# A change to a kernel

A Trainium2 kernel in Tile. Each change is traced through the code before it is run; then its result is given, and at the end why.

## The inputs

From the reference program:

~~~python
D_MODEL = 1024
BATCH = 1
SEQ = 1024
DEPTH = 1
ATT_HEAD_DIM = 64
ATT_HEADS = (D_MODEL // 2) // ATT_HEAD_DIM
ATT_W = ATT_HEADS * ATT_HEAD_DIM
IDX_HEADS = 4
IDX_DIM = 64
TOPK_MAX = 256
Q_BLOCK = 128
HG_KDIM = 128
HG_VDIM = 128
HG_HEADS = (D_MODEL // 2) // HG_VDIM
HG_W = HG_HEADS * HG_VDIM
HG_CHUNK = 64
MIX_W = ATT_W + HG_W
D_FF = 4 * D_MODEL
ROPE_THETA = 10000.0
ALPHA = (2.0 * DEPTH) ** 0.25
BETA = (8.0 * DEPTH) ** -0.25
LN_EPS = 1e-5
RMS_EPS = 1e-6
SPLIT_SIZES = (ATT_W, ATT_W, ATT_W,
               IDX_HEADS * IDX_DIM, IDX_DIM, IDX_HEADS,
               HG_HEADS * HG_KDIM, HG_HEADS * HG_KDIM,
               HG_W, HG_W)
N_IN_COLS = sum(SPLIT_SIZES)
kernel_name = "hymba_dsa_hgrn2_deepnorm"
_drawn_inputs = setup_inputs
def setup_inputs(seed: int = 0) -> dict:
    key = jax.random.key(seed)
    ks = jax.random.split(key, 12)
    f32 = jnp.float32
    x = jax.random.normal(ks[0], (BATCH, SEQ, D_MODEL), f32)
    w_in = jax.random.normal(ks[1], (DEPTH, D_MODEL, N_IN_COLS), f32) * D_MODEL ** -0.5
    w_o = jax.random.normal(ks[2], (DEPTH, MIX_W, D_MODEL), f32) * (MIX_W ** -0.5 * BETA)
    lb_logits = jax.random.normal(ks[3], (DEPTH + 1, HG_HEADS, HG_KDIM), f32) * 0.5
    hg_norm_g = 1.0 + 0.02 * jax.random.normal(ks[4], (DEPTH, HG_HEADS, HG_VDIM), f32)
    ln1_g = 1.0 + 0.02 * jax.random.normal(ks[5], (DEPTH, D_MODEL), f32)
    ln1_b = 0.02 * jax.random.normal(ks[6], (DEPTH, D_MODEL), f32)
    w_up = jax.random.normal(ks[7], (DEPTH, D_MODEL, D_FF), f32) * D_MODEL ** -0.5
    w_down = jax.random.normal(ks[8], (DEPTH, D_FF, D_MODEL), f32) * (D_FF ** -0.5 * BETA)
    ln2_g = 1.0 + 0.02 * jax.random.normal(ks[9], (DEPTH, D_MODEL), f32)
    ln2_b = 0.02 * jax.random.normal(ks[10], (DEPTH, D_MODEL), f32)
    return {"x": x, "w_in": w_in, "w_o": w_o, "lb_logits": lb_logits, "hg_norm_g": hg_norm_g,
            "ln1_g": ln1_g, "ln1_b": ln1_b, "w_up": w_up, "w_down": w_down,
            "ln2_g": ln2_g, "ln2_b": ln2_b}
def setup_inputs(seed=0):
    import zlib
    import numpy as np
    out = dict(_drawn_inputs(seed))
    spreads = {}
    factors = {}
    for name, (base, spread) in spreads.items():
        noise = np.random.default_rng([zlib.crc32(name.encode()), seed]).standard_normal(out[name].shape)
        drawn = base * np.exp(spread * noise) if base else spread * noise
        out[name] = __import__('jax').numpy.asarray(drawn.astype(out[name].dtype))
    for name, factor in factors.items():
        out[name] = (out[name] * factor).astype(out[name].dtype)
    return out
~~~

## The kernel

This version passes the check below.

~~~python
from contextlib import ExitStack
import concourse.bass as bass
import concourse.tile as tile
from concourse import mybir
from concourse._compat import with_exitstack
F32 = mybir.dt.float32
F32R = mybir.dt.float32r
I32 = mybir.dt.int32
U8 = mybir.dt.uint8
I8 = mybir.dt.int8
F16 = mybir.dt.float16
AF = mybir.ActivationFunctionType
OP = mybir.AluOpType
AX = mybir.AxisListType
PSUM = bass.MemoryType.PSUM
DRAM = bass.MemoryType.DRAM
S = 1024
DM = 1024
P = 128
NT = S // P
NK = DM // P
H = 8
HD = 64
IH = 4
GH = 4
DFF = 4096
TOPK = 256
ALPHA = 2.0 ** 0.25
LN_EPS = 1e-5
RMS_EPS = 1e-6
NEG = -1.0e30
OUTCAST = -1.0e38
HUGE = 3.0e38
CQ, CK, CV, CI, CHQ, CHF, CHI, CHG = 0, 512, 1024, 1536, 1860, 2372, 2884, 3396
NI = 324
TC = {"schedule_with_timeline_sim": True}
@with_exitstack
def layer(ctx, tc, x, w_in, w_o, lb_logits, hg_norm_g, ln1_g, ln1_b, w_up, w_down, ln2_g, ln2_b,
          rope_tab, turn_tab, ident_c, causal_c, level_c, block_c, out, probe=None):
    nc = tc.nc
    PE, ACT, DVE, POOL = nc.tensor, nc.scalar, nc.vector, nc.gpsimd
    def dma(dst, src):
        return nc.sync.dma_start(dst, src)
    def rows(ap, c0, c1, k0, nk):
        return ap[k0 * P:(k0 + nk) * P, c0:c1].rearrange("(a p) n -> p a n", p=P)
    def spread(ap, n):
        return bass.AP(tensor=ap.tensor, offset=ap.offset, ap=[[0, P], [1, n]])
    w_in, w_o, w_up, w_down, x = w_in[0], w_o[0], w_up[0], w_down[0], x[0]
    out = out[0]
    base = ctx.enter_context(tc.tile_pool(name="base", bufs=1))
    psum = ctx.enter_context(tc.tile_pool(name="psum", bufs=1, space=PSUM))
    dram = ctx.enter_context(tc.tile_pool(name="dram", bufs=1, space=DRAM))
    def bank(tag, bufs, shape=(P, 512), name="ps"):
        return psum.tile(list(shape), F32, name=name, tag=tag, bufs=bufs)
    def mm_bank(shape=(P, 512)):
        return bank("mm", 4, shape)
    def tr_bank(shape=(P, 4, P)):
        return bank("tr", 2, shape)
    def ou_bank(shape=(P, 512)):
        return bank("ou", 2, shape)
    ident = base.tile([P, P], F32, name="ident")
    dma(ident, ident_c)
    def xt_tile():
        return base.tile([P, 4, NK, P], F32R, name="xt", tag="xt", bufs=4)
    def split_out(hi, lo, src, eng=None):
        first = ACT.activation(hi, src, AF.Copy)
        (eng or DVE).tensor_tensor(lo, src, hi.bitcast(F32), op=OP.subtract)
        return first
    def behind(a, b):
        tc.add_manual_dep(a.ins, b.ins.name, mybir.DependencyInfo(
            mybir.DependencyClass.Sync, mybir.DependencyReason.DATA), reason="order of the work")
    lo_count = [0]
    def weight(srcs, shape, pool_every=2, after=None, halves=False, pool=None):
        raw = (pool or base).tile([P] + shape, F32, name="wraw", tag="wraw", bufs=4 if pool else 2)
        off = 0
        for s in srcs:
            n = s.shape[-1]
            if len(shape) == 2:
                dma(raw[:, :, off:off + n], s)
            else:
                dma(raw[:, off:off + n], s)
            off += n
        w = base.tile([P, 2] + shape, F32R, name="w", tag="w", bufs=5)
        lo_count[0] += 1
        eng = POOL if pool_every and lo_count[0] % pool_every == 0 else DVE
        if halves:
            for a in range(shape[0]):
                hi, lo = [w[:, i, a].rearrange("p (x h d) -> p x h d", x=2, d=32) for i in range(2)]
                split_out(hi, lo, raw[:, a].rearrange("p (h x d) -> p x h d", x=2, d=32), eng)
            return w
        hi = split_out(w[:, 0], w[:, 1], raw, eng)
        if after is not None:
            behind(hi, after)
        return w
    def mm3(ps, ah, al, bh, bl, first, last):
        PE.matmul(ps, ah, bh, start=first, stop=False)
        PE.matmul(ps, ah, bl, start=False, stop=False)
        PE.matmul(ps, al, bh, start=False, stop=last)
    XH = [xt_tile(), xt_tile()]
    XL = [xt_tile(), xt_tile()]
    es_s = ctx.enter_context(ExitStack())
    s_pool = es_s.enter_context(tc.tile_pool(name="s_pool", bufs=1, reuse_waits="tile"))
    score = [s_pool.tile([P, P * (3 + j)], F32, name=f"score{j}") for j in range(6)]
    causal = s_pool.tile([P, 2 * P], F32, name="causal")
    es_t = ctx.enter_context(ExitStack())
    tk = es_t.enter_context(tc.tile_pool(name="tk", bufs=1, reuse_waits="tile"))
    es_a0 = ctx.enter_context(ExitStack())
    a0 = es_a0.enter_context(tc.tile_pool(name="a0", bufs=1, reuse_waits="tile"))
    cs = a0.tile([P, NT, 3, 32], F32, name="cs")
    es_x = ctx.enter_context(ExitStack())
    xp = es_x.enter_context(tc.tile_pool(name="xp", bufs=1, reuse_waits="tile", side="right"))
    es_k = ctx.enter_context(ExitStack())
    def turn_x(t):
        xn = xp.tile([P, DM], F32, name="xn", bufs=5)
        dma(xn, x[t * P:(t + 1) * P, :])
        for g in range(2):
            ps = tr_bank()
            for i in range(4):
                PE.transpose(ps[:, i], xn[:, (4 * g + i) * P:(4 * g + i + 1) * P], ident)
            split_out(XH[t // 4][:, t % 4, 4 * g:4 * g + 4, :], XL[t // 4][:, t % 4, 4 * g:4 * g + 4, :], ps)
    def in_weights(segs, pool_every=1, pool=None):
        n = sum(b - a for a, b in segs)
        return [weight([rows(w_in, a, b, 2 * kp, 2) for a, b in segs], [2, n], pool_every, pool=pool) for kp in range(4)]
    def natural(segs, evac, ws=None):
        n = sum(b - a for a, b in segs)
        ws = ws or in_weights(segs)
        for pr in range(4):
            ps = [mm_bank((P, n)) for _ in range(2)]
            for k in range(NK):
                w = ws[k // 2]
                for i in range(2):
                    t = 2 * pr + i
                    mm3(ps[i], XH[t // 4][:, t % 4, k, :], XL[t // 4][:, t % 4, k, :],
                        w[:, 0, k % 2, :], w[:, 1, k % 2, :], k == 0, k == NK - 1)
            for i in range(2):
                evac(2 * pr + i, ps[i])
            yield
    def turned(c0, dst):
        ws = [weight([rows(w_in, c0, c0 + 512, 2 * kp, 2)], [2, 512], 1, halves=True) for kp in range(4)]
        for g in range(2):
            for i in range(2):
                ps = [mm_bank() for _ in range(2)]
                for k in range(NK):
                    w = ws[k // 2]
                    for b in range(2):
                        sl = slice((2 * b + g) * P, (2 * b + g + 1) * P)
                        mm3(ps[b].rearrange("p (t n) -> p t n", t=4), w[:, 0, k % 2, sl], w[:, 1, k % 2, sl],
                            XH[i][:, :, k, :], XL[i][:, :, k, :], k == 0, k == NK - 1)
                n = slice(i * 512, (i + 1) * 512)
                for b in range(2):
                    u = kq.tile([P, 512], F32, name="ru", bufs=2)
                    v = kq.tile([P, 512], F32, name="rv", bufs=2)
                    DVE.tensor_tensor(u, ps[b], tab[:, 0, n], op=OP.mult)
                    DVE.tensor_tensor(v, ps[1 - b], tab[:, 1, n], op=OP.mult)
                    POOL.tensor_tensor(u, u, v, op=OP.add if b else OP.subtract)
                    parts = kq.tile([P, 2, 512], F32R, name="rparts", bufs=2)
                    split_out(parts[:, 0], parts[:, 1], u)
                    for j in range(2):
                        dma(dst[j, 4 * g:4 * g + 4, b, :, n], parts[:, j].bitcast(F32))
                yield
    def transposed(segs, evac):
        ws = [weight([rows(w_in, a, b, 2 * kp, 2) for a, b in segs], [2, 512], 1) for kp in range(4)]
        for c in range(4):
            ps = [mm_bank() for _ in range(2)]
            for k in range(NK):
                w = ws[k // 2]
                sl = slice(c * P, (c + 1) * P)
                for i in range(2):
                    mm3(ps[i].rearrange("p (t n) -> p t n", t=4), w[:, 0, k % 2, sl], w[:, 1, k % 2, sl],
                        XH[i][:, :, k, :], XL[i][:, :, k, :], k == 0, k == NK - 1)
            for i in range(2):
                evac(c, i, ps[i])
            yield
    first, irs = [], {}
    iqs = ikh = ikl = iw = None
    def idx_evac(t, ps):
        nonlocal iqs, ikh, ikl, iw
        pv = ps[:, :320].rearrange("p (h b d) -> p h b d", h=5, b=2)
        t1 = a0.tile([P, 5, 2, 32], F32, name="rope1", bufs=2)
        t2 = a0.tile([P, 5, 2, 32], F32, name="rope2", bufs=2)
        DVE.tensor_tensor(t1, pv, cs[:, t, 0:1, :].unsqueeze(1).to_broadcast([P, 5, 2, 32]), op=OP.mult)
        for b in range(2):
            DVE.tensor_tensor(t2[:, :, b, :], pv[:, :, 1 - b, :], cs[:, t, 1 + b:2 + b, :].to_broadcast([P, 5, 32]),
                              op=OP.mult)
        if t == 0:
            iqs = a0.tile([P, IH, 768], F32R, name="iqs")
            ikh = a0.tile([P, S], F32R, name="ikh")
            ikl = a0.tile([P, S], F32R, name="ikl")
            iw = a0.tile([P, NT, IH], F32, name="iw")
        rr = a0.tile([P, 5, 2, HD], F32, name="ir", bufs=4)
        for i, eng in enumerate((DVE, POOL)):
            eng.tensor_tensor(rr[:, :, i].rearrange("p h (b d) -> p h b d", b=2), t1, t2, op=OP.add)
        rr = rr.rearrange("p h i d -> p h (i d)")
        first.append(ACT.activation(iw[:, t, :], ps[:, 320:324], AF.Copy, scale=0.0625))
        irs[t] = rr
    def turn_idx(t):
        rr, sl = irs.pop(t), slice(t * P, (t + 1) * P)
        tp = tr_bank((P, P))
        PE.transpose(tp, rr[:, 4], ident)
        split_out(ikh[:, sl], ikl[:, sl], tp)
        if t >= 2:
            sq = slice((t - 2) * P, (t - 1) * P)
            tp = tr_bank()
            for h in range(IH):
                PE.transpose(tp[:, h], rr[:, h], ident)
            ACT.activation(iqs[:, :, sq], tp, AF.Copy)
            DVE.tensor_tensor(iqs[64:, :, sq], tp[64:], iqs[64:, :, sq].bitcast(F32), op=OP.subtract)
    turn_x(0)
    turn_x(1)
    ws = in_weights([(CI, CI + NI)], 2, xp)
    dma(cs, rope_tab)
    ig = natural([(CI, CI + NI)], idx_evac, ws)
    for pr in range(4):
        if pr < 3:
            turn_x(2 * pr + 2)
            turn_x(2 * pr + 3)
        next(ig)
        if pr:
            turn_idx(2 * pr - 2)
            turn_idx(2 * pr - 1)
    es_x.close()
    kq = es_k.enter_context(tc.tile_pool(name="kq", bufs=1, reuse_waits="tile", side="right"))
    tab = kq.tile([P, 2, S], F32, name="tab")
    behind(dma(tab, turn_tab), first[5])
    behind(dma(causal, causal_c), first[7])
    def logits():
        turn_idx(6)
        turn_idx(7)
        for j in range(6):
            t = j + 2
            W = P * (t + 1)
            for h in range(IH):
                for c0 in range(0, W, 512):
                    n = min(512, W - c0)
                    ps = ou_bank()
                    PE.matmul(ps[:, :n], iqs[:, h, j * P:(j + 1) * P], ikh[:, c0:c0 + n], start=True, stop=False)
                    PE.matmul(ps[:, :n], iqs[:, h, j * P:(j + 1) * P], ikl[:, c0:c0 + n], start=False, stop=True)
                    sl = slice(c0, c0 + n)
                    r = kq.tile([P, 512], F32, name="relu", bufs=2)
                    ACT.activation(r[:, :n], ps[:, :n], AF.Relu)
                    if h == 0:
                        DVE.tensor_scalar(score[j][:, sl], r[:, :n], iw[:, t, h:h + 1], None, op0=OP.mult)
                    else:
                        DVE.scalar_tensor_tensor(score[j][:, sl], r[:, :n], iw[:, t, h:h + 1], score[j][:, sl],
                                                 op0=OP.mult, op1=OP.add)
                yield
            POOL.affine_select(score[j][:, t * P:], score[j][:, t * P:], pattern=[[-1, P]], compare_op=OP.is_ge,
                               fill=OUTCAST, base=0, channel_multiplier=1)
    qd = dram.tile([2, H, 2, 32, S], F32, name="qd")
    kd = dram.tile([2, H, 2, 32, S], F32, name="kd")
    vd = dram.tile([S, 512], F32, name="vd")
    NB = 4
    junk = tk.tile([P, S], U8, name="junk")
    equal = tk.tile([P, S], F16, name="equal")
    pos = tk.tile([P, S], F16, name="pos")
    thr = tk.tile([P, 6], F32, name="thr")
    rest = tk.tile([P, 6], F32, name="rest")
    wide = [P * (3 + j) for j in range(6)]
    def reach(j, at, op, res):
        DVE.tensor_scalar(junk[:, :wide[j]], score[j], at, 0.0, op0=op, op1=OP.add, accum_out=res)
    def topk_counts():
        cnt = tk.tile([P, NB], F32, name="cnt")
        cand = tk.tile([P, NB], I32, name="cand")
        acc = tk.tile([P, NB], I32, name="acc")
        cur = thr[:, :NB].bitcast(I32)
        for j in range(NB):
            reach(j, 0.0, OP.is_ge, cnt[:, j:j + 1])
        DVE.tensor_scalar(cur, cnt, float(TOPK), -1.0, op0=OP.is_lt, op1=OP.mult)
        yield
        for b in range(30, -1, -1):
            DVE.tensor_scalar(cand, cur, 1 << b, None, op0=OP.bitwise_xor)
            for j in range(NB):
                reach(j, cand[:, j:j + 1].bitcast(F32), OP.is_ge, cnt[:, j:j + 1])
            DVE.tensor_scalar(acc, cnt, float(TOPK), None, op0=OP.is_ge)
            DVE.copy_predicated(cur, acc, cand)
            yield
    def topk_signs():
        n = 6 - NB
        sjunk = tk.tile([P, S], I8, name="sjunk")
        cnt = tk.tile([P, n], F32, name="scnt")
        cand = tk.tile([P, n], I32, name="scand")
        cur = tk.tile([P, n], I32, name="scur")
        acc = tk.tile([P, n], I32, name="sacc")
        need = tk.tile([P, n], F32, name="need")
        for j in range(n):
            DVE.memset(need[:, j:j + 1], float(2 * TOPK - wide[NB + j]))
        def signs(bias):
            for j in range(n):
                ACT.activation(sjunk[:, :wide[NB + j]], score[NB + j], AF.Sign,
                               bias=0.0 if bias is None else bias[:, j:j + 1], scale=1.0,
                               accum_out=cnt[:, j:j + 1])
        signs(None)
        DVE.tensor_tensor(cnt, cnt, need, op=OP.is_lt)
        DVE.tensor_scalar(cur, cnt, -1.0, None, op0=OP.mult)
        DVE.tensor_scalar(cur, cur, -(1 << 31), None, op0=OP.bitwise_xor)
        yield
        for b in range(30, -1, -1):
            DVE.tensor_scalar(cand, cur, 1 << b, None, op0=OP.bitwise_xor)
            signs(cand.bitcast(F32))
            DVE.tensor_tensor(acc, cnt, need, op=OP.is_ge)
            DVE.copy_predicated(cur, acc, cand)
            yield
        t = thr[:, NB:]
        DVE.tensor_scalar(t.bitcast(I32), cur, -(1 << 31), None, op0=OP.bitwise_xor)
        least = tk.tile([P, n], F32, name="least")
        for j in range(n):
            w = wide[NB + j]
            reach(NB + j, t[:, j:j + 1], OP.is_gt, cnt[:, j:j + 1])
            for c in range(0, w, 512):
                hide = tk.tile([P, 512], F32, name="hide")[:, :min(512, w - c)]
                sc = score[NB + j][:, c:min(w, c + 512)]
                DVE.tensor_scalar(hide, sc, t[:, j:j + 1], HUGE, op0=OP.is_le, op1=OP.mult)
                DVE.tensor_tensor_reduce(hide, hide, sc, 1.0, least[:, j:j + 1] if c else HUGE, op0=OP.add,
                                         op1=OP.min, accum_out=least[:, j:j + 1])
            yield
        DVE.tensor_scalar(acc, cnt, float(TOPK), None, op0=OP.is_ge)
        DVE.copy_predicated(t, acc, least)
        yield
    def select(js):
        for j in js:
            w = wide[j]
            reach(j, thr[:, j:j + 1], OP.is_gt, rest[:, j:j + 1])
            DVE.tensor_scalar(rest[:, j:j + 1], rest[:, j:j + 1], -1.0, float(TOPK), op0=OP.mult, op1=OP.add)
            DVE.tensor_scalar(equal[:, :w], score[j], thr[:, j:j + 1], None, op0=OP.is_equal)
            DVE.tensor_tensor_scan(pos[:, :w], equal[:, :w], equal[:, :w], 0.0, op0=OP.add, op1=OP.max)
            DVE.scalar_tensor_tensor(equal[:, :w], pos[:, :w], rest[:, j:j + 1], equal[:, :w], op0=OP.is_le,
                                     op1=OP.mult)
            DVE.scalar_tensor_tensor(score[j], score[j], thr[:, j:j + 1], equal[:, :w], op0=OP.is_gt, op1=OP.add)
            DVE.tensor_scalar(score[j], score[j], -1.0, -NEG, op0=OP.add, op1=OP.mult)
            yield
    def topk_a():
        yield from topk_counts()
        yield from select(range(NB))
    def topk_b():
        yield from topk_signs()
        yield from select(range(NB, 6))
    level = block = normg = lbs = oml = None
    def hgrn_consts():
        nonlocal level, block, normg, lbs, oml
        level = a1.tile([P, 5, 32], U8, name="level")
        levelf = a1.tile([P, 5, 32], F32, name="levelf")
        dma(levelf, level_c)
        DVE.tensor_copy(level, levelf)
        block = a1.tile([P, 32], F32, name="block")
        dma(block, block_c)
        normg = a1.tile([P, 512], F32, name="normg")
        dma(normg, spread(hg_norm_g, 512))
        lbs = a1.tile([P, 2, GH], F32, name="lbs")
        oml = a1.tile([P, GH], F32, name="oml")
        raw = a1.tile([8, P], F32, name="lbraw")
        dma(raw, lb_logits.rearrange("r h k -> (r h) k"))
        ps = tr_bank((P, 8))
        PE.transpose(ps, raw, ident[:8, :8])
        e = a1.tile([P, 2, GH], F32, name="lbe")
        m = a1.tile([P, GH], F32, name="lbm")
        ACT.activation(e.rearrange("p r h -> p (r h)"), ps, AF.Copy)
        DVE.tensor_tensor(m, e[:, 0], e[:, 1], op=OP.max)
        DVE.tensor_tensor(e, e, m.unsqueeze(1).to_broadcast([P, 2, GH]), op=OP.subtract)
        ACT.activation(e, e, AF.Exp)
        DVE.tensor_tensor(m, e[:, 0], e[:, 1], op=OP.add)
        DVE.reciprocal(m, m)
        DVE.tensor_tensor(lbs[:, 0], e[:, 0], m, op=OP.mult)
        DVE.tensor_scalar(oml, lbs[:, 0], -1.0, 1.0, op0=OP.mult, op1=OP.add)
    def hi_evac(t, ps):
        ACT.activation(HI[:, t, :], ps, AF.Copy)
    hgp = {}
    def hgrn_evac(pair):
        def evac(c, half, ps):
            h = 2 * pair + c // 2
            if c % 2 == 0:
                q = a1.tile([P, 4, P], F32, name="hgq", bufs=5)
                ACT.activation(q.rearrange("p c n -> p (c n)"), ps, AF.Copy)
                hgp[h, half, "q"] = q
            else:
                f = a1.tile([P, 512], F32, name="hgf", bufs=3)
                ACT.activation(f, ps, AF.Sigmoid)
                POOL.tensor_scalar(f, f, oml[:, h:h + 1], lbs[:, 0, h:h + 1], op0=OP.mult, op1=OP.add)
                hgp[h, half, "f"] = f
        return evac
    state = {}
    def rms_scale(ss, n, eps):
        POOL.tensor_scalar(ss, ss, 1.0 / n, eps, op0=OP.mult, op1=OP.add)
        POOL.tensor_tensor(ss, ss, mhalf[:, :1].to_broadcast(list(ss.shape)), op=OP.pow)
    mhalf = base.tile([P, 1], F32, name="mhalf")
    POOL.memset(mhalf, -0.5)
    def hgrn_unit(h, half):
        hg_bank = tr_bank if h % 2 else ou_bank
        q, f = hgp.pop((h, half, "q")), hgp.pop((h, half, "f"))
        kk = a1.tile([P, 4, P], F32, name="hgk", bufs=4)
        kf = kk.rearrange("p c n -> p (c n)")
        qf = q.rearrange("p c n -> p (c n)")
        tot = a1.tile([P, 512], F32, name="hgt", bufs=4)
        A = hgA[half]
        D = a1.tile([P, 4, 32], F32, name="hgD", bufs=4)
        POOL.tensor_scalar(kf, f, -1.0, 1.0, op0=OP.mult, op1=OP.add)
        hs = slice(h * P, (h + 1) * P)
        T, off = [f], 0
        for li in range(7):
            n = 256 >> li
            t2 = T[-1].rearrange("p (b two) -> p b two", two=2)
            T.append(tot[:, off:off + n])
            POOL.tensor_tensor(T[-1], t2[:, :, 0], t2[:, :, 1], op=OP.mult)
            off += n
        def blocks(m, n, at, by):
            lv = hg_bank((P, 4, n))
            for c in range(4):
                for i in at:
                    PE.matmul(lv[i:i + m, c], kk[:, c, i:i + m], q[:, c, i + by:i + by + n], start=True, stop=True)
            return lv
        lv = blocks(32, 32, range(0, P, 32), 0)
        DVE.tensor_tensor(qf, qf, f, op=OP.mult)
        DVE.tensor_tensor(D, lv, block.unsqueeze(1).to_broadcast([P, 4, 32]), op=OP.mult)
        yield
        for li in range(7):
            m = 1 << li
            nb = 256 // m
            if li < 5:
                lv = blocks(32, 32, range(0, P, 32), 0)
            else:
                lv = blocks(m, m, range(0, P, 2 * m), m)
            t2 = T[li].rearrange("p (b two) -> p b two", two=2)
            qv = qf.rearrange("p (b two m) -> p b two m", two=2, m=m)
            kv = kf.rearrange("p (b two m) -> p b two m", two=2, m=m)
            DVE.tensor_tensor(qv[:, :, 1, :], qv[:, :, 1, :], t2[:, :, 0:1].to_broadcast([P, nb, m]), op=OP.mult)
            DVE.tensor_tensor(kv[:, :, 0, :], kv[:, :, 0, :], t2[:, :, 1:2].to_broadcast([P, nb, m]), op=OP.mult)
            if li < 5:
                DVE.copy_predicated(D, level[:, li:li + 1, :].to_broadcast([P, 4, 32]), lv)
            if li == 4:
                for i in range(0, P, 32):
                    POOL.tensor_copy(A[i:i + 32, :, i:i + 32], D[i:i + 32])
            if li > 4:
                for i in range(0, P, 2 * m):
                    ACT.activation(A[i:i + m, :, i + m:i + 2 * m], lv[i:i + m], AF.Copy)
            yield
        T = T[-1]
        tp = hg_bank((P, 4, P))
        for c in range(4):
            PE.transpose(tp[:, c], kk[:, c], ident)
        kt = a1.tile([P, 4, P], F32, name="hgkt", bufs=1)
        ACT.activation(kt, tp, AF.Copy)
        U = hg_bank((P, 4, P))
        nu = 4 if half == 0 else 3
        for c in range(nu):
            PE.matmul(U[:, c], kt[:, c], HI[:, 4 * half + c, hs], start=True, stop=True)
        st = []
        for c in range(4):
            st.append(state.get(h))
            if c < nu:
                s = a1.tile([P, P], F32, name="hgst", bufs=9)
                if state.get(h) is None:
                    DVE.tensor_copy(s, U[:, c])
                else:
                    DVE.scalar_tensor_tensor(s, state[h], T[:, c:c + 1], U[:, c], op0=OP.mult, op1=OP.add)
                state[h] = s
        yield
        o = hg_bank((P, 4, P))
        for c in range(4):
            PE.matmul(o[:, c], A[:, c], HI[:, 4 * half + c, hs], start=True, stop=st[c] is None)
            if st[c] is not None:
                PE.matmul(o[:, c], q[:, c], st[c], start=False, stop=True)
        ss = a1.tile([P, 4], F32, name="hgss", bufs=4)
        for c in range(4):
            sq = a1.tile([P, P], F32, name="hgsq", bufs=2)
            ACT.activation(sq, o[:, c], AF.Square, accum_out=ss[:, c:c + 1])
        rms_scale(ss, P, RMS_EPS)
        for c in range(4):
            DVE.scalar_tensor_tensor(HI[:, 4 * half + c, hs], o[:, c], ss[:, c:c + 1], normg[:, hs],
                                     op0=OP.mult, op1=OP.mult)
        yield
    def hgrn():
        live = []
        for n in range(25):
            if n % 5 == 0 and n // 5 < GH:
                live.append(zip(hgrn_unit(n // 5, 0), hgrn_unit(n // 5, 1)))
            for u in live:
                next(u, None)
            yield
    def v_evac(t, ps):
        r = a1.tile([P, 512], F32, name="vr", bufs=1)
        ACT.activation(r, ps, AF.Copy)
        dma(vd[t * P:(t + 1) * P, :], r)
    def gates(pair, pool, **kw):
        c0 = CHG + 256 * pair
        ws = [weight([rows(w_in, c0, c0 + 256, 4 * kp, 4)], [4, 256], 1) for kp in range(2)]
        for q in range(4):
            ps = [mm_bank((P, 256)) for _ in range(2)]
            for k in range(NK):
                w = ws[k // 4]
                for i in range(2):
                    t = 2 * q + i
                    mm3(ps[i], XH[t // 4][:, t % 4, k, :], XL[t // 4][:, t % 4, k, :],
                        w[:, 0, k % 4, :], w[:, 1, k % 4, :], k == 0, k == NK - 1)
            for i in range(2):
                hv = HI[:, 2 * q + i, 256 * pair:256 * pair + 256]
                g = pool.tile([P, 256], F32, name="gate", bufs=2, **kw)
                ACT.activation(g, ps[i], AF.Sigmoid)
                DVE.tensor_tensor(g, g, ps[i], op=OP.mult)
                POOL.tensor_tensor(hv, hv, g, op=OP.mult)
            yield
    def hgrn_cols(pair):
        return [(c + h * P, c + (h + 1) * P) for h in (2 * pair, 2 * pair + 1) for c in (CHQ, CHF)]
    groups = {1: lambda: turned(CK, kd), 5: lambda: turned(CQ, qd),
              9: lambda: natural([(CHI, CHI + 512)], hi_evac),
              13: lambda: transposed(hgrn_cols(0), hgrn_evac(0)),
              17: lambda: transposed(hgrn_cols(1), hgrn_evac(1)),
              21: lambda: natural([(CV, CV + 512)], v_evac),
              25: lambda: gates(0, a1)}
    def even(gen, a, b, n):
        return gen, {at: n * (at - a) // (b - a) for at in range(a + 1, b + 1)}, b
    side = [even(logits(), 0, 2, 25), even(topk_a(), 2, 18, 36), even(topk_b(), 2, 22, 38),
            (hgrn(), {15: 4, 16: 5, 17: 9, 18: 10, 19: 14, 20: 15, 21: 21, 22: 25}, 22)]
    done = [0] * len(side)
    for at in range(1, 29):
        if at in groups:
            g = groups[at]()
        if at == 9:
            es_k.close()
            es_a0.close()
            es_h = ctx.enter_context(ExitStack())
            h_pool = es_h.enter_context(tc.tile_pool(name="h_pool", bufs=1, reuse_waits="tile", side="right"))
            HI = h_pool.tile([P, NT, 512], F32, name="HI")
            es_a1 = ctx.enter_context(ExitStack())
            a1 = es_a1.enter_context(tc.tile_pool(name="a1", bufs=1, reuse_waits="tile"))
            hgA = [a1.tile([P, 4, P], F32, name=f"hgA{i}") for i in range(2)]
            for i in range(2):
                POOL.memset(hgA[i], 0.0)
            hgrn_consts()
        next(g, None)
        for i, (gen, upto, end) in enumerate(side):
            while done[i] < upto.get(at, 0):
                next(gen, None)
                done[i] += 1
            if at == end:
                for _ in gen:
                    pass
        if probe and "score" in probe and at == 2:
            for j in range(6):
                dma(probe["score"][j * P:(j + 1) * P, :P * (3 + j)], score[j])
    if probe and "hgo" in probe:
        for t in range(NT):
            dma(probe["hgo"][t * P:(t + 1) * P, :], HI[:, t, :])
    if probe and "bias" in probe:
        for j in range(6):
            dma(probe["bias"][j * P:(j + 1) * P, :P * (3 + j)], score[j])
    g1 = gates(1, base, tag="wraw")
    next(g1)
    es_a1.close()
    es_t.close()
    MH, ML = [None] * 2, [None] * 2
    def turn_hg():
        for t in range(NT):
            if t % 4 == 0:
                MH[t // 4], ML[t // 4] = xt_tile(), xt_tile()
            ps = tr_bank()
            for i in range(4):
                PE.transpose(ps[:, i], HI[:, t, i * P:(i + 1) * P], ident)
            split_out(MH[t // 4][:, t % 4, 4:, :], ML[t // 4][:, t % 4, 4:, :], ps)
            yield
    es_b = ctx.enter_context(ExitStack())
    qp = es_b.enter_context(tc.tile_pool(name="qp", bufs=1, reuse_waits="tile"))
    bp = es_b.enter_context(tc.tile_pool(name="bp", bufs=1, reuse_waits="tile"))
    scale = HD ** -0.5
    PT, LAG, FT = 8, 2, 5
    pairs, probs, parts = {}, {}, {}
    def fetch(hp, after=None):
        qs = qp.tile([P, 2, S], F32R, name="qs", bufs=2)
        for j in range(2):
            dma(qs[j * HD:(j + 1) * HD].bitcast(F32), qd[j, 2 * hp:2 * hp + 2].rearrange("h x d s -> (x d) h s"))
        ks = []
        for hh in range(2):
            ks.append(base.tile([P, 2, S], F32R, name="ks", tag="w", bufs=5))
            for r in range(2):
                d = dma(ks[hh][r * HD:(r + 1) * HD].bitcast(F32), kd[:, 2 * hp + hh].rearrange("j x d s -> (x d) j s"))
                if after is not None:
                    behind(d, after)
        va = bq.tile([P, NT, P], F32, name="va", bufs=2) if hp else bp.tile([P, NT, P], F32, name="va0")
        dma(va, vd[:, hp * P:(hp + 1) * P].rearrange("(t p) n -> p t n", p=P))
        pairs[hp] = {"ks": ks, "qs": qs, "va": va}
    def scores(hp, t):
        ks, qs = pairs[hp]["ks"], pairs[hp]["qs"]
        W = P * (t + 1)
        mask = causal[:, P:] if t == 0 else causal if t == 1 else score[t - 2]
        cuts = 1 if W <= 512 else 2
        n = W // cuts
        if "sums" not in pairs[hp]:
            pairs[hp]["sums"] = bp.tile([P, NT, 2], F32, name="sums", bufs=2)
        sums = pairs[hp]["sums"][:, t]
        mx = bp.tile([P, 2, 2], F32, name="mx", bufs=4)
        nm = bp.tile([P, 2], F32, name="nm", bufs=4)
        pr = [bp.tile([P, S], F32, name="pr", bufs=4) if t > 3 else bp.tile([P, 512], F32, name="prs", bufs=4)
              for _ in range(2)]
        for hh in range(2):
            for ci in range(cuts):
                c = slice(ci * n, (ci + 1) * n)
                ps = mm_bank()
                PE.matmul(ps[:, :n], qs[:, hh, t * P:(t + 1) * P], ks[hh][:, 0, c], start=True, stop=False)
                PE.matmul(ps[:, :n], qs[:, hh, t * P:(t + 1) * P], ks[hh][:, 1, c], start=False, stop=True)
                DVE.tensor_tensor_reduce(pr[hh][:, c], ps[:, :n], mask[:, c], 1.0, mx[:, 0, hh:hh + 1] if ci else -HUGE,
                                         op0=OP.add, op1=OP.max, accum_out=mx[:, ci, hh:hh + 1])
        POOL.tensor_scalar(nm, mx[:, cuts - 1], -scale, None, op0=OP.mult)
        for hh in range(2):
            pairs[hp]["last"] = ACT.activation(pr[hh][:, :W], pr[hh][:, :W], AF.Exp, bias=nm[:, hh:hh + 1],
                                               scale=scale, accum_out=sums[:, hh:hh + 1])
        probs[hp, t] = pr
    def turn(hp, m, c):
        parts[hp, m, c] = []
        for hh in range(2):
            pt = bp.tile([P, 2, 2, P], F32, name="pt", bufs=PT)
            tp = tr_bank((P, 2, 2, P))
            n = 4 if c < m else 3
            for i in range(2):
                for g in range(2 * c, 2 * c + 2 if c < m or i else 2 * c + 1):
                    PE.transpose(tp[:, g % 2, i], probs[hp, 2 * m + i][hh][:, g * P:(g + 1) * P], ident)
            if c < m:
                cp = [(pt.rearrange("p g t n -> p (g t n)"), tp.rearrange("p g t n -> p (g t n)"))]
            else:
                cp = [(pt[:, 0], tp[:, 0]), (pt[:, 1, 1], tp[:, 1, 1])]
            for d, u in cp:
                if hh:
                    ACT.activation(d, u, AF.Copy)
                else:
                    DVE.tensor_copy(d, u)
            parts[hp, m, c].append(pt)
    def gather(n, hp, m, c):
        half, i = divmod(2 * m, 4)
        if c == 0 and i == 0:
            pairs[hp]["o", half] = ou_bank((P, 4, P))
        o, va, pt = pairs[hp]["o", half], pairs[hp]["va"], parts.pop((hp, m, c))
        for g in (0, 1) if c < m else (1, 0):
            for hh in range(2):
                sl = slice(hh * HD, (hh + 1) * HD)
                lhs = va[:, 2 * c + g, sl]
                if m == 0:
                    if g == 1:
                        PE.matmul(o[sl, i], va[:, 0, sl], pt[hh][:, 0, 0], start=True, stop=True)
                    PE.matmul(o[sl, i + 1], lhs, pt[hh][:, g, 1], start=g == 1, stop=g == 0)
                elif c < m or g == 0:
                    PE.matmul(o[sl, i:i + 2], lhs, pt[hh][:, g], start=c == 0 and g == 0, stop=c == m)
                else:
                    PE.matmul(o[sl, i + 1], lhs, pt[hh][:, 1, 1], start=False, stop=False)
        if c == m and i == 2:
            sums = pairs[hp]["sums"][:, 4 * half:4 * half + 4]
            wide = bq.tile([P, 4, 2, HD], F32, name="wide", bufs=2)
            DVE.reciprocal(sums, sums)
            POOL.tensor_copy(wide, sums.unsqueeze(3).to_broadcast([P, 4, 2, HD]))
            late.append((n, hp, half, o, wide))
    late = []
    def normalise(due, hp, half, o, wide):
        ps = tr_bank()
        for i in range(4):
            PE.matmul(ps[:, i], wide[:, i].rearrange("p h d -> p (h d)"), ident, start=True, stop=True)
        r = bq.tile([P, 4, P], F32, name="recip", bufs=2)
        ACT.activation(r, ps, AF.Copy)
        DVE.tensor_tensor(r, o, r, op=OP.mult)
        split_out(MH[half][:, :, hp, :], ML[half][:, :, hp, :], r, POOL)
    units = [(hp, m) for hp in range(H // 2) for m in (0, 2, 1, 3)]
    plan, before = [], []
    for u, (hp, m) in enumerate(units):
        turns = [("turn", hp, m, c) for c in range(m + 1)]
        plan += [("scores", hp, 2 * m)] + before[:len(before) // 2]
        plan += [("scores", hp, 2 * m + 1)] + before[len(before) // 2:]
        before = turns
    plan += before
    turned_ = [p for p in plan if p[0] == "turn"]
    fetch(0)
    hgt = turn_hg()
    next(g1)
    nt = ns = 0
    for n, (kind, hp, *u) in enumerate(plan):
        if kind == "scores":
            scores(hp, *u)
            if ns < 4:
                next(hgt)
                next(hgt)
            if ns < 2:
                next(g1)
            if ns == 4:
                for _ in hgt:
                    pass
                es_h.close()
                bq = es_b.enter_context(tc.tile_pool(name="bq", bufs=1, reuse_waits="tile", side="right"))
            if (ns == 4 or ns > 8 and u[0] == FT) and hp < 3:
                fetch(hp + 1, pairs[hp]["last"])
            ns += 1
        else:
            turn(hp, *u)
            nt += 1
            if nt > LAG:
                gather(nt, *turned_[nt - 1 - LAG][1:])
                if late and late[0][0] + 2 <= nt:
                    normalise(*late.pop(0))
    for p in turned_[nt - LAG:]:
        gather(nt, *p[1:])
    for u in late:
        normalise(*u)
    last = pairs[3]["last"]
    es_b.close()
    es_s.close()
    fp = ctx.enter_context(tc.tile_pool(name="fp", bufs=1, reuse_waits="tile"))
    ACC = fp.tile([P, NT, DM], F32, name="ACC")
    def ln_consts(g, b):
        gt = fp.tile([P, DM], F32, name="lng")
        bt = fp.tile([P, DM], F32, name="lnb")
        dma(gt, spread(g, DM))
        dma(bt, spread(b, DM))
        return gt, bt
    def layer_norm(t, gb, cuts, engs, then=None):
        st = fp.tile([P, 2, 6], F32, name="bst", bufs=2)
        mv = fp.tile([P, 2], F32, name="bmv", bufs=2)
        for i in range(2):
            DVE.bn_stats(st[:, i], ACC[:, t, i * 512:(i + 1) * 512])
        DVE.bn_aggr(mv, st)
        rms_scale(mv[:, 1:2], 1, LN_EPS)
        ranges = [slice(i * DM // cuts, (i + 1) * DM // cuts) for i in range(cuts)]
        for c in ranges:
            DVE.scalar_tensor_tensor(ACC[:, t, c], ACC[:, t, c], mv[:, 0:1], gb[0][:, c], op0=OP.subtract, op1=OP.mult)
        for c, eng in zip(ranges, engs):
            if eng is DVE:
                DVE.scalar_tensor_tensor(ACC[:, t, c], ACC[:, t, c], mv[:, 1:2], gb[1][:, c], op0=OP.mult, op1=OP.add)
            else:
                ACT.mul(ACC[:, t, c], ACC[:, t, c], mv[:, 1:2])
                POOL.tensor_tensor(ACC[:, t, c], ACC[:, t, c], gb[1][:, c], op=OP.add)
            if then:
                then(c)
    ln1 = ln_consts(ln1_g, ln1_b)
    NH, NL = [None] * 2, [None] * 2
    def turn_x1(half, ts):
        if NH[half] is None:
            NH[half], NL[half] = xt_tile(), xt_tile()
        for t in ts:
            for g in range(2):
                ps = tr_bank()
                for i in range(4):
                    PE.transpose(ps[:, i], ACC[:, 4 * half + t, (4 * g + i) * P:(4 * g + i + 1) * P], ident)
                split_out(NH[half][:, t, 4 * g:4 * g + 4, :], NL[half][:, t, 4 * g:4 * g + 4, :], ps)
    for half in range(2):
        cs_ = slice(half * 512, half * 512 + 512)
        ws = [weight([rows(w_o, half * 512, half * 512 + 512, 2 * kp, 2)], [2, 512], 1, after=last) for kp in range(4)]
        for prt in range(4):
            ps = [mm_bank() for _ in range(2)]
            for k in range(NK):
                for i in range(2):
                    t = 2 * prt + i
                    mm3(ps[i], MH[t // 4][:, t % 4, k, :], ML[t // 4][:, t % 4, k, :],
                        ws[k // 2][:, 0, k % 2, :], ws[k // 2][:, 1, k % 2, :], k == 0, k == NK - 1)
            for i in range(2):
                t = 2 * prt + i
                xr = fp.tile([P, 512], F32, name="xr", bufs=3)
                dma(xr, x[t * P:(t + 1) * P, cs_])
                DVE.scalar_tensor_tensor(ACC[:, t, cs_], xr, ALPHA, ps[i], op0=OP.mult, op1=OP.add)
                if half == 1:
                    layer_norm(t, ln1, 1, [POOL])
            if half == 1 and prt in (1, 2):
                turn_x1(0, (2 * prt - 2, 2 * prt - 1))
    if probe and "x1" in probe:
        for t in range(NT):
            dma(probe["x1"][t * P:(t + 1) * P, :], ACC[:, t])
    ln2 = ln_consts(ln2_g, ln2_b)
    ND = DFF // P
    CH = 2
    NC = ND // CH
    wus, wds, hs_ = {}, {}, {}
    def up_weights(c):
        wus[c] = [weight([w_up[:, (c * CH + d) * P:(c * CH + d + 1) * P].rearrange("(a p) n -> p a n", p=P)],
                         [NK, P]) for d in range(CH)]
    def down_weights(c):
        wds[c] = [weight([w_down[(c * CH + d) * P:(c * CH + d + 1) * P, :]], [DM]) for d in range(CH)]
    def up(c, half):
        for d in range(CH):
            ps = ou_bank()
            for k in range(NK):
                mm3(ps.rearrange("p (t n) -> p t n", t=4), wus[c][d][:, 0, k], wus[c][d][:, 1, k],
                    NH[half][:, :, k, :], NL[half][:, :, k, :], k == 0, k == NK - 1)
            r = fp.tile([P, 512], F32, name="r", bufs=2)
            ACT.activation(r, ps, AF.Relu)
            h2 = fp.tile([P, 512], F32, name="h2", bufs=2)
            POOL.tensor_tensor(h2, r, r, op=OP.mult)
            ht = fp.tile([P, 2, 512], F32R, name="ht", bufs=8)
            split_out(ht[:, 0], ht[:, 1], h2)
            hs_[c, half, d] = ht
    def down(cs):
        for t in range(NT):
            for g in range(2):
                gs = slice(g * 512, (g + 1) * 512)
                ts = slice((t % 4) * P, (t % 4 + 1) * P)
                ps = mm_bank()
                cd = [(c, d) for c in cs for d in range(CH)]
                for c, d in cd:
                    ht = hs_[c, t // 4, d]
                    mm3(ps, ht[:, 0, ts], ht[:, 1, ts], wds[c][d][:, 0, gs], wds[c][d][:, 1, gs],
                        (c, d) == cd[0], (c, d) == cd[-1])
                if cs[0] == 0:
                    DVE.scalar_tensor_tensor(ACC[:, t, gs], ACC[:, t, gs], ALPHA, ps, op0=OP.mult, op1=OP.add)
                else:
                    DVE.tensor_tensor(ACC[:, t, gs], ACC[:, t, gs], ps, op=OP.add)
            if cs[-1] == NC - 1:
                layer_norm(t, ln2, *((2, [DVE, POOL]) if t == NT - 1 else (1, [POOL])),
                           lambda c: dma(out[t * P:(t + 1) * P, c], ACC[:, t, c]))
    for c in range(NC):
        up_weights(c)
        down_weights(c)
        for half in range(2):
            up(c, half)
            if c == 0 and half == 0:
                turn_x1(1, range(4))
        if c == NC - 1:
            down([c - 1, c])
        elif c < NC - 2:
            down([c])
_INS = ["x", "w_in", "w_o", "lb_logits", "hg_norm_g", "ln1_g", "ln1_b", "w_up", "w_down", "ln2_g", "ln2_b"]
def _tables():
    import numpy as np
    half = HD // 2
    inv = np.power(np.float32(10000.0), -np.arange(half, dtype=np.float32) / np.float32(half)).astype(np.float32)
    ang = (np.arange(S, dtype=np.float32)[:, None] * inv[None, :]).astype(np.float32)
    cos, sin = np.cos(ang).astype(np.float32), np.sin(ang).astype(np.float32)
    tab = np.stack([cos, -sin, sin], 1).reshape(NT, P, 3, half).transpose(1, 0, 2, 3)
    causal = np.zeros((P, 2 * P), np.float32)
    causal[:, P:] = np.where(np.arange(P)[None, :] <= np.arange(P)[:, None], 0.0, NEG)
    level = np.zeros((P, 5, 32), np.float32)
    s, t = np.arange(P)[:, None] % 32, np.arange(32)[None, :]
    for i in range(5):
        m = 1 << i
        level[:, i] = (s // (2 * m) == t // (2 * m)) & ((s // m) % 2 == 0) & ((t // m) % 2 == 1)
    turn = np.stack([np.tile(cos.T, (4, 1)), np.tile(sin.T, (4, 1))], 1)
    return {"rope_tab": np.ascontiguousarray(tab), "turn_tab": turn, "ident_c": np.eye(P, dtype=np.float32),
            "causal_c": causal, "level_c": level,
            "block_c": (s == t).astype(np.float32)}
def kernel(**inputs):
    import numpy as np
    import concourse.bacc as bacc
    from concourse.bass_utils import run_bass_kernel_spmd
    nc = bacc.Bacc("TRN2", target_bir_lowering=False, num_devices=1)
    arrays, args = {}, []
    for name, a in [(n, inputs[n]) for n in _INS] + list(_tables().items()):
        a = np.ascontiguousarray(a)
        arrays[f"in_{name}_dram"] = a
        args.append(nc.dram_tensor(f"in_{name}_dram", a.shape, mybir.dt.from_np(a.dtype), kind="ExternalInput").ap())
    out = nc.dram_tensor("out_0_dram", (1, S, DM), F32, kind="ExternalOutput").ap()
    with tile.TileContext(nc, **TC) as tc:
        layer(tc, *args, out)
    r = run_bass_kernel_spmd(nc, [arrays], core_ids=[0])
    return r.results[0]["out_0_dram"]
~~~

## The check

Each version is built for the chip and then run in the instruction-level simulator with its race detector on. The run must end, and the outputs must be finite and agree with the reference within bounds. A version can fail by a data race, a semaphore race, a deadlock, NaN or inf, wrong values, a read of memory that it has not written, or a refusal by the build. The simulator fills memory that was never written with NaN and refuses most reads of bytes that still belong to an earlier tile. Tile gives a tile its slot at its first write; tiles of one tag take their slots in the order in which the code first writes them, while other ready work may be reordered; a deadlock over slots is found when the kernel is built.

## Change 1, to the kernel above

~~~diff
--- before.py
+++ after.py
@@ -560,10 +560,11 @@
     qp = es_b.enter_context(tc.tile_pool(name="qp", bufs=1, reuse_waits="tile"))
     bp = es_b.enter_context(tc.tile_pool(name="bp", bufs=1, reuse_waits="tile"))
     scale = HD ** -0.5
+    PB = 5, 4
     PT, LAG, FT = 8, 2, 5
     pairs, probs, parts = {}, {}, {}
     def fetch(hp, after=None):
-        qs = qp.tile([P, 2, S], F32R, name="qs", bufs=2)
+        qs = bq.tile([P, 2, S], F32R, name="qs1") if hp % 2 else qp.tile([P, 2, S], F32R, name="qs")
         for j in range(2):
             dma(qs[j * HD:(j + 1) * HD].bitcast(F32), qd[j, 2 * hp:2 * hp + 2].rearrange("h x d s -> (x d) h s"))
         ks = []
@@ -573,7 +574,7 @@
                 d = dma(ks[hh][r * HD:(r + 1) * HD].bitcast(F32), kd[:, 2 * hp + hh].rearrange("j x d s -> (x d) j s"))
                 if after is not None:
                     behind(d, after)
-        va = bq.tile([P, NT, P], F32, name="va", bufs=2) if hp else bp.tile([P, NT, P], F32, name="va0")
+        va = bq.tile([P, NT, P], F32, name="va1") if hp % 2 else bp.tile([P, NT, P], F32, name="va")
         dma(va, vd[:, hp * P:(hp + 1) * P].rearrange("(t p) n -> p t n", p=P))
         pairs[hp] = {"ks": ks, "qs": qs, "va": va}
     def scores(hp, t):
@@ -587,7 +588,7 @@
         sums = pairs[hp]["sums"][:, t]
         mx = bp.tile([P, 2, 2], F32, name="mx", bufs=4)
         nm = bp.tile([P, 2], F32, name="nm", bufs=4)
-        pr = [bp.tile([P, S], F32, name="pr", bufs=4) if t > 3 else bp.tile([P, 512], F32, name="prs", bufs=4)
+        pr = [bp.tile([P, S], F32, name="pr", bufs=PB[0]) if t > 3 else bp.tile([P, 512], F32, name="prs", bufs=PB[1])
               for _ in range(2)]
         for hh in range(2):
             for ci in range(cuts):
@@ -640,7 +641,7 @@
                     PE.matmul(o[sl, i + 1], lhs, pt[hh][:, 1, 1], start=False, stop=False)
         if c == m and i == 2:
             sums = pairs[hp]["sums"][:, 4 * half:4 * half + 4]
-            wide = bq.tile([P, 4, 2, HD], F32, name="wide", bufs=2)
+            wide = bq.tile([P, 4, 2, HD], F32, name="wide")
             DVE.reciprocal(sums, sums)
             POOL.tensor_copy(wide, sums.unsqueeze(3).to_broadcast([P, 4, 2, HD]))
             late.append((n, hp, half, o, wide))
@@ -649,7 +650,7 @@
         ps = tr_bank()
         for i in range(4):
             PE.matmul(ps[:, i], wide[:, i].rearrange("p h d -> p (h d)"), ident, start=True, stop=True)
-        r = bq.tile([P, 4, P], F32, name="recip", bufs=2)
+        r = bq.tile([P, 4, P], F32, name="recip")
         ACT.activation(r, ps, AF.Copy)
         DVE.tensor_tensor(r, o, r, op=OP.mult)
         split_out(MH[half][:, :, hp, :], ML[half][:, :, hp, :], r, POOL)
~~~

### Trace

1. The hunks, in order.
 - Hunk 1: adds `PB = 5, 4`. `qs` becomes one slot in `qp` (tag `qs`) for even hp and one slot in `bq` (tag `qs1`) for odd hp; each is 2·1024·4 = 8192 B per partition.
 - Hunk 2: `va` becomes one slot in `bp` (tag `va`) for even hp and one in `bq` (tag `va1`) for odd hp, 4096 B each.
 - Hunk 3: `pr` goes from 4 slots to 5; `prs` stays at 4.
 - Hunks 4 and 5: `wide` and `recip` drop from 2 slots to 1, taking the pool's `bufs=1`.

2. Name check: is `bq` bound when `fetch` needs it? `fetch(0)` runs before `bq` exists, but 0 % 2 selects `qp` and `bp`, and the conditional expression leaves the other arm unevaluated. `fetch(1)` runs at `ns == 4`, in the line after `bq = es_b.enter_context(...)`. The name is bound there.

3. Space.
 - `base`: ident 512, `xt` 4·16384 = 65536, `wraw` 2·4096 = 8192, `w` 5·8192 = 40960, plus `mhalf`; about 115232.
 - `s_pool`: 512·33 + 1024 = 17920. Subtotal 133152.
 - Old `qp`+`bp`: 16384 + 4096 + 16384 (`pr`) + 8192 (`prs`) + 16384 (`pt`) = 61440 plus small tiles. Old `bq`: 8192 + 4096 + 4096 = 16384. Sum 210976 plus a few hundred bytes, against about 212992.
 - New `qp`+`bp`: 8192 + 4096 + 20480 + 8192 + 16384 = 57344 plus the same small tiles. New `bq`: 8192 + 4096 + 2048 + 2048 = 16384. Sum 206880 plus small tiles.
 
 The total falls by 4096 B. `HI` is 8·512·4 = 16384, equal to `bq`, so the earlier period with `h_pool` also fits. The Trainium skill's SBUF page gives about 208 KiB usable per partition on trn2.

4. `qs1` now lands in bytes that belonged to `HI`. Are those readers finished? `HI` is last read by the transposes in `turn_hg`, and the eight `next(hgt)` calls at ns = 0 to 3 trace all of them before `es_h.close()`. `bq` has `reuse_waits="tile"`, so the first write is ordered behind `HI`'s accessors. `gates(1, ...)` has four yields, and its four `next(g1)` calls end at ns = 1. None of this work needs `qs1`, so no cycle arises.

5. Single `qs` slots. The t order per hp is 0, 1, 4, 5, 2, 3, 6, 7. `fetch(1)` comes at ns = 4, `fetch(2)` after `scores(1,5)` (ns = 11), `fetch(3)` after `scores(2,5)` (ns = 19). `qs` of hp 0 is last read by `scores(0,7)` at ns = 7, before `fetch(2)`; `qs1` of hp 1 is last read at ns = 15, before `fetch(3)`. Each reuse waits only on earlier scores.

6. Single `va` slots. Could `fetch(2)` overwrite values still wanted? At ns = 11 the turns of hp 0 number 1+3+2+4 = 10, so nt = 10 and gathers 0 to 7 are traced. Gathers 8 and 9, `(0,3,2)` and `(0,3,3)`, still read the old `va`. The tile handle in `pairs[0]` remains the old one, and its release depends on all accessors, including the later-traced ones, so the new DMA waits for them. Does anything in those gathers wait on the DMA? They need `pt` tiles from turns 8 and 9, already traced, and an `ou` bank; neither needs hp 2's `va`. The next first write of tag `va` is simply late, and no cycle closes. `fetch(3)` against `va1` has the same shape: gathers `(1,3,2)` and `(1,3,3)` finish without hp 3's data.

7. Single `wide`. It is written at m = 1 and m = 3, at turn indices 5, 9, 15, 19 and so on. Index 5 is gathered at nt = 8 and normalised at nt = 10; index 9 is gathered at nt = 12. So the PE reads precede the next `POOL.tensor_copy(wide, ...)`. At the end, index 35 is gathered at nt = 38 and normalised at nt = 40, while index 39 is gathered after the loop. The slot is free in each case.

8. Single `recip`. Write, multiply in place, then `split_out` reads, all within one `normalise`. The next ACT copy waits for the POOL subtraction, whose inputs are `r` and `MH`; neither depends on the next `normalise`.

9. Five `pr` slots. Scores 4 and 5 take four; `scores(0,6)` hh 0 can take the fifth, and hh 1 waits for a slot of t = 4. Those are read by `turn(0,2,c)`, all traced before `scores(0,6)`, and those turns need only `tr` banks and `pt`. `pt` slots are returned by gathers two turns behind. The odd count leaves no circular hold.

10. Operand kinds and shapes are unchanged, and `fp` later opens over shifted neighbours with tile waits on attention work that never reads `fp`. The riskiest new access is the `va` DMA of `fetch(2)`, traced ahead of two old readers; the release after the gathers' `lhs = va[...]` reads closes it. The forecast is a pass.

Verdict before the run: it passes the check (chance of passing: 90 in 100).

### Result

The version passed the check.

## Why change 1 passed

A near version deadlocked:

~~~text
DeadlockException: Deadlock detected!
Tile qs_5522 (needed by I-5523, InstDMACopy from kernel.py::43) is waiting for a slot of tag 'qs' (without tag= or offset=, a tile's tag is its name) of pool 'qp' (bufs=1); all of that tag's slots are held by qs_4839.
Tile wraw_6595 (needed by I-6596, InstDMACopy from kernel.py::43) is waiting for a slot of tag 'wraw' (without tag= or offset=, a tile's tag is its name) of pool 'base' (bufs=2); all of that tag's slots are held by wraw_6585, wraw_6590.
[cut]
~~~

From that version to this one:

~~~diff
--- before.py
+++ after.py
@@ -561,6 +561,6 @@
     bp = es_b.enter_context(tc.tile_pool(name="bp", bufs=1, reuse_waits="tile"))
     scale = HD ** -0.5
-    PB = (6, 2)
-    PT, LAG, FT = 8, 1, 5
+    PB = 5, 4
+    PT, LAG, FT = 8, 2, 5
     pairs, probs, parts = {}, {}, {}
     def fetch(hp, after=None):
@@ -575,5 +575,5 @@
                 if after is not None:
                     behind(d, after)
-        va = bq.tile([P, NT, P], F32, name="va", bufs=2) if hp else bp.tile([P, NT, P], F32, name="va0")
+        va = bq.tile([P, NT, P], F32, name="va1") if hp % 2 else bp.tile([P, NT, P], F32, name="va")
         dma(va, vd[:, hp * P:(hp + 1) * P].rearrange("(t p) n -> p t n", p=P))
         pairs[hp] = {"ks": ks, "qs": qs, "va": va}
~~~

The tightest place is the short-probability tag, `name="prs", bufs=PB[1]`. `turn(0, 1, 0)` transposes t = 2 and t = 3 into one bank per hh. t = 2 is read again by `turn(0, 1, 1)` (`range(2 * c, ... 2 * c + 1)`, g = 2). So t = 2 and t = 3 must be resident together, and the one `nm` write of t = 3 needs both heads' reduces before either `Exp`: four tiles. `PB = 5, 4` gives four. The five `pr` slots likewise hold the four tiles of t = 6 and 7.

The near version had `PB = (6, 2)`. Both `prs` slots hold t = 2, so t = 3 waits for their release. That needs `turn(0, 1, 1)`, whose banks come after the two `tr` banks of `turn(0, 1, 0)`, which wait for t = 3. Tile's first-write order then holds `mx` for t = 6 and 7 behind t = 3, and the four `mm` banks fill. Unissued matmuls keep hp 0's `qs`, so `qs_5522` likely waits on `qs_4839` as a consequence; the `wraw` wait follows further down. The printed part of the message does not name `prs`; the rest is cut. The `LAG` and `va` edits close no cycle in the code; not run alone.

The rule comes from the code's slot counts and Tile's first-write order.

On a chip. No chip run of this version is shown, and a pass in the simulator leaves that open.

The trace in hindsight. Steps 5 to 8 decided the halved tags, and their counts recompute: `fetch(2)` at ns = 11 with nt = 10 and gathers 8 and 9 outstanding; `wide` written at nt = 8 and 12 with its normalise at nt = 10 between. Step 3's drop from 210976 to 206880 also holds. Step 9 covered only `pr`; step 1 noted `prs` at four, but no step showed that four is what `turn(hp, 1, c)` needs with two `tr` banks. That is the narrow place the near version exposes. The result settles the doubts of steps 5 and 6 over single `qs` and `va` slots.

To carry over. When a tag's slot count is split or lowered, count the tiles that one consumer group needs resident together, including a tile read again by a later consumer that needs another bank. Then check whether the banks already held wait on a tile that still lacks a slot.
